# A change to a kernel

A Trainium2 kernel in raw Bass. Each change is traced through the code before it is run; then its result is given, and at the end why.

## The inputs

From the reference program:

~~~python
D_MODEL = 1024
BATCH = 1
SEQ = 2048
DEPTH = 1
N_META = 16
RWKV_WIDTH = D_MODEL // 2
HEAD_DIM = 64
RWKV_HEADS = RWKV_WIDTH // HEAD_DIM
W_LORA = 64
A_LORA = 64
G_LORA = 128
RWKV_PROJ = 3 * RWKV_WIDTH + W_LORA + A_LORA + G_LORA
RWKV_SPLITS = [RWKV_WIDTH, 2 * RWKV_WIDTH, 3 * RWKV_WIDTH, 3 * RWKV_WIDTH + W_LORA, 3 * RWKV_WIDTH + W_LORA + A_LORA]
GN_EPS = 64e-5
S5_WIDTH = D_MODEL // 2
S5_GROUP = 16
S5_GROUPS = S5_WIDTH // S5_GROUP
S5_STATE = 64
N_BRANCH = 2
PROJ_WIDTH = RWKV_PROJ + S5_WIDTH + N_BRANCH * D_MODEL
D_FF = 2816
CONV_W = 3
RMS_EPS = 1e-6
kernel_name = "rwkv7_s5_gated_hybrid_block"
~~~

The reference program's inputs, by name, type and shape:

~~~text
x: float32 [1, 2048, 1024]
meta_tokens: float32 [16, 1024]
norm_mix_pre: float32 [1, 1024]
norm_mix_post: float32 [1, 1024]
w_in: float32 [1, 1024, 4352]
rwkv_shift_mu: float32 [1, 1792]
rwkv_w0: float32 [1, 512]
rwkv_w_up: float32 [1, 64, 512]
rwkv_a0: float32 [1, 512]
rwkv_a_up: float32 [1, 64, 512]
rwkv_g_up: float32 [1, 128, 512]
rwkv_k_k: float32 [1, 512]
rwkv_k_a: float32 [1, 512]
rwkv_r_k: float32 [1, 8, 64]
rwkv_ln_gain: float32 [1, 512]
rwkv_ln_bias: float32 [1, 512]
rwkv_w_branch: float32 [1, 512, 1024]
s5_lambda_re: float32 [1, 32, 64]
s5_lambda_im: float32 [1, 32, 64]
s5_log_dt: float32 [1, 32]
s5_b_re: float32 [1, 32, 64, 16]
s5_b_im: float32 [1, 32, 64, 16]
s5_c_re: float32 [1, 32, 16, 64]
s5_c_im: float32 [1, 32, 16, 64]
s5_d: float32 [1, 512]
s5_w_glu: float32 [1, 512, 2048]
w_out: float32 [1, 1024, 1024]
norm_ffn_pre: float32 [1, 1024]
norm_ffn_post: float32 [1, 1024]
ffn_w_up: float32 [1, 1024, 5632]
ffn_conv_w: float32 [1, 3, 2816]
ffn_conv_b: float32 [1, 2816]
ffn_w_down: float32 [1, 2816, 1024]
~~~

## The kernel

This version passes the check below. Parts that the changes do not touch are left out, as marked.

~~~python
import math
from contextlib import ExitStack
import concourse.bass as bass
from concourse import mybir
F32 = mybir.dt.float32
F32R = mybir.dt.float32r
BF16 = mybir.dt.bfloat16
ALU = mybir.AluOpType
ACT = mybir.ActivationFunctionType
P = 128
D_MODEL, SEQ, N_META = 1024, 2048, 16
T = N_META + SEQ
# ... lines 13 to 57 left out
def norm_in_projection(nc, name, sems, psum, src, gain_rows, x_hi, x_lo, weight, consts, w_tiles, mu, s5_small, s5_bc, s5_tab, s5_u, s5_y, rwkv_out, gate_out, ident, pre):
# ... lines 59 to 61 left out
    (small_loaded, act_small, small_ready, setup_own, setup_done, toep_zeroed, bc_loaded, b_products, b_ready, out_products, out_built,
     in_products, in_built, cs_products, cs_built, rho_copied, kernel_done, kernel_copied, skip_made, kernel_ready, e_turned, e_ready, tab_stored) = sems(name + "_tab", [
        "small_loaded", "act_small", "small_ready", "setup_own", "setup_done", "toep_zeroed", "bc_loaded", "b_products", "b_ready", "out_products",
        "out_built", "in_products", "in_built", "cs_products", "cs_built", "rho_copied", "kernel_done", "kernel_copied", "skip_made", "kernel_ready",
# ... lines 66 to 76 left out
    FIRST_BUILD, ONE_BUILD = 3, 6
    TAB_DMAS = 1 + C
    with ExitStack() as ctx:
# ... lines 80 to 116 left out
        unit, gains, _ = carve((3, D_MODEL), (D_MODEL,), (D_MODEL // 2,))
        squares = area[:, 4 * D_MODEL:4 * D_MODEL + D_MODEL // 2].bitcast(BF16)
        rows = (pre[:, 0:D_MODEL], pre[:, D_MODEL:2 * D_MODEL], fine[:].rearrange("p j g f -> p (j g f)")[:, 0:D_MODEL],
                coarse[:].rearrange("p j g f -> p (j g f)")[:, 0:D_MODEL])
        ROWS, UNITS, TURNS = 4, 3, 2
        ROW_TILES = [(t, t * P, min(P, T - t * P)) for t in range(-(-T // P))]
        N_ROW_TILES = len(ROW_TILES)
        def turned_ps(t, n):
            s = t % TURNS
            return psum[:, 4 + 2 * s:6 + 2 * s, :].rearrange("p b (k t) -> p (b k) t", k=4)[:, :, 0:n]
        y_t = pre[:, 0:2 * TWO * N].rearrange("p (s g c) -> p s g c", s=2, g=TWO)
        first_raw = (weight[:], mixed[:, 1, 0:KD * P].rearrange("p (k c) -> p k c", k=KD))
        with nc.Block() as block:
            @block.sync
            def _(sp):
                for buffer, source in consts:
                    sp.dma_start(buffer, source).then_inc(consts_loaded, 16)
                for m in range(SLOTS):
                    sp.dma_start(first_raw[m], w_tiles[m]).then_inc(weight_loaded, 16)
                sp.wait_ge(consts_loaded, 32)
        block = ctx.enter_context(nc.Block())
        TILES = M_S5 + M_RWKV + M_GATE
        LAST = TILES // 2 - 1
        S5_END, RWKV_END = M_S5 // 2, (M_S5 + M_RWKV) // 2
        UNROLLED = S5_END + 1
        WIDTHS = (416, 416, 416, 408, 408)
        NB = len(WIDTHS)
        STARTS = [sum(WIDTHS[:n]) for n in range(NB)]
        block_of = lambda n: slice(STARTS[n], STARTS[n] + WIDTHS[n])
        TABLES_AT, INJECT_AT, OUTPUT_AT = 3, 1, 3
        PRODUCT_BANKS, Y_BANK = (0, 1, 2, 3, 7), 6
        FIRST_RWKV, FIRST_GATE = M_S5, M_S5 + M_RWKV
        FIRST_SETS = 3 * KD
        FIRST_BANKS = 4
        FIRST_PRODUCTS = 2 * NB
        TURNED_BEFORE = 5
        MATMULS_BETWEEN = 9
        first_bank = lambda j: j % FIRST_BANKS
        row_tiles_of = lambda n: -(-(STARTS[n] + WIDTHS[n]) // P)
        def tile_loop(eng, body, after_rwkv=None):
            for i in range(1, UNROLLED):
                for v in range(SLOTS):
                    body(2 * i + v, i, v, "s5" if i < S5_END else "rwkv")
            with eng.Fori(UNROLLED, RWKV_END) as i:
                for v in range(SLOTS):
                    body(2 * i + v, i, v, "rwkv")
            if after_rwkv:
                after_rwkv()
            with eng.Fori(RWKV_END, LAST) as i:
                for v in range(SLOTS):
                    body(2 * i + v, i, v, "gate")
            for v in range(SLOTS):
                body(2 * LAST + v, LAST, v, "gate")
        def builds_of(m):
# ... lines 171 to 176 stand in the diff
        def _(sp):
            def load(m):
                if isinstance(m, int) and m >= TILES:
                    return
                sp.wait_ge(split_lo, m + SLOTS)
                sp.dma_start(weight[:], w_tiles[bass.ds(m, 1)].rearrange("o p k c -> p (o k) c")).then_inc(weight_loaded, 16)
            def store_s5(m, v):
                sp.wait_ge(evacuated, m * NB + 2 * NB if m >= SLOTS else NB + FIRST_PRODUCTS - 1 + m)
                groups = P // S5_GROUP
                for a in range(S5_CHUNK):
                    dst = s5_u[a * S5_GROUP:(a + 1) * S5_GROUP, m * groups:(m + 1) * groups, :].rearrange("h g c -> g h c")
                    sp.dma_start(dst, mixed[:, v, a * S5_CHUNKS:(a + 1) * S5_CHUNKS]).then_inc(s5_stored[v], 16)
            def store_rwkv(m, v):
                sp.wait_ge(mixed_ready, m + 1 + SLOTS - FIRST_RWKV)
                sp.dma_start(rwkv_out[bass.ds(m - FIRST_RWKV, 1)].rearrange("o p t -> p (o t)"), mixed[:, v, :]).then_inc(stored[v], 16)
            def store_gate(m, v):
                sp.wait_ge(evacuated, m * NB + 2 * NB)
                sp.dma_start(gate_out[bass.ds(m - FIRST_GATE, 1)].rearrange("o p t -> p (o t)"), mixed[:, v, :]).then_inc(stored[v], 16)
            def load_bc(k):
                if later(k):
                    sp.wait_ge(b_products, 4 * k)
                    sp.wait_ge(out_products, 4 * k)
                sp.dma_start(bc, s5_bc[bass.ds(k, 1)].rearrange("o p x g h -> p (o x) g h")).then_inc(bc_loaded, 16)
            def store_tables(k):
                sp.wait_ge(e_ready, k + 1)
                sp.wait_ge(kernel_ready, k + 1)
                for a in range(C):
                    sp.dma_start(s5_tab[bass.ds(2 * k, TWO), a * H:(a + 1) * H, TAB_OWN + a * H:TAB_ALL].rearrange("g h x -> h g x"),
                                 kernel_t[0:H, :, 0:P - a * H]).then_inc(tab_stored, 16)
                sp.dma_start(s5_tab[bass.ds(2 * k, TWO), :, 0:TAB_OWN].rearrange("g p x -> p g x"), stage).then_inc(tab_stored, 16)
            def load_group(g, w):
                if isinstance(g, int) and g >= G:
                    return
                if not isinstance(g, int) or g >= TWO:
                    sp.wait_ge(y_done, g)
                sp.dma_start(tab[:, w], s5_tab[bass.ds(g, 1)].rearrange("o p x -> p (o x)")).then_inc(tab_loaded[w], 16)
                sp.dma_start(u[:, w], s5_u[:, bass.ds(g, 1), :].rearrange("p o c -> p (o c)")).then_inc(u_loaded[w], 16)
            def store_y(t, v, w):
                sp.wait_ge(y_ready, 2 * t + 1 + w + TWO)
                for a in range(C):
                    dst = s5_y[:, bass.ds(2 * H * t + H * w, H), a, :].rearrange("n h c -> h n c")
                    sp.dma_start(dst, y_t[a * H:(a + 1) * H, v, w, :].rearrange("h (n c) -> h n c", n=N_BLOCKS)).then_inc(y_stored[v], 16)
            for v in range(SLOTS):
                sp.sem_inc(stored[v], 16)
                sp.sem_inc(y_stored[v], 16)
            for t, at, n in ROW_TILES:
                if t >= ROWS:
                    sp.wait_ge(unit_ready, t - ROWS + 1)
                sp.dma_start(rows[t % ROWS][0:n], src[at:at + n, :]).then_inc(rows_loaded[t % ROWS], 16)
                if t == 0:
                    sp.dma_start(gains, gain_rows).then_inc(gain_loaded, 16)
            sp.dma_start(given[:], s5_small).then_inc(small_loaded, 16)
            load(2)
            sp.wait_ge(pad_ready, 1)
            load_bc(0)
            sp.dma_start(s5_tab[:, :, TAB_OWN:TAB_ALL].rearrange("g p x -> p g x"), pre[:, 0:P].unsqueeze(1).broadcast_to([P, G, P])).then_inc(toep_zeroed, 16)
            sp.wait_ge(toep_zeroed, 16)
            store_s5(0, 0)
            load(3)
            store_s5(1, 1)
            def tile(m, i, v, kind):
# ... lines 238 to 251 stand in the diff
                    t = m - FIRST_GATE
                    load_group(2 * t + 2, 0)
                    load_group(2 * t + 3, 1)
                    store_y(t, v, 0)
                    store_gate(m, v)
                    if not (isinstance(m, int) and m == TILES - 1):
                        store_y(t, v, 1)
            def scan_begins():
                sp.wait_ge(tab_stored, 16 * TAB_DMAS * BUILDS)
                for v in range(SLOTS):
                    sp.wait_ge(s5_stored[v], 16 * S5_CHUNK * S5_END)
                for w in range(TWO):
                    load_group(w, w)
                store_rwkv(FIRST_GATE - 1, 1)
            tile_loop(sp, tile, scan_begins)
            sp.wait_ge(stored[0], 16 * (M_RWKV + M_GATE) // 2 + 16)
            sp.wait_ge(y_stored[0], 16 * TWO * C * BUILDS // 2 + 16)
        @block.tensor
        def _(pe):
            pe.sem_inc(products_done, SLOTS * NB)
            pe.sem_inc(y_done, 1)
            def turn(t, at, n):
                pe.wait_ge(unit_ready, t + 1)
                if t >= TURNS:
                    pe.wait_ge(lo_ready, t - TURNS + 1)
                for k in range(KD):
                    mm = nc.tensor.transpose(turned_ps(t, n)[:, k, :], unit[0:n, t % UNITS, k * P:(k + 1) * P], ident[0:n, 0:n])
                mm.then_inc(turned, 1)
            def first_tiles(at, end):
                for at in range(at, min(end, FIRST_PRODUCTS * FIRST_SETS)):
                    j, k, q = at // FIRST_SETS, at % FIRST_SETS // 3, at % 3
                    m, n = j % SLOTS, j // SLOTS
                    if at % FIRST_SETS == 0:
                        pe.wait_ge(lo_ready, row_tiles_of(n))
                        pe.wait_ge(split_lo, m + 1 + SLOTS)
                        if j >= FIRST_BANKS:
                            pe.wait_ge(evacuated, NB + j - FIRST_BANKS + 1)
                    w, x = ((w_hi, x_hi), (w_hi, x_lo), (w_lo, x_hi))[q]
                    mm = nc.tensor.matmul(psum[:, first_bank(j), 0:WIDTHS[n]], w[:, m, k, :], x[:, k, block_of(n)], start=(k == 0 and q == 0), stop=(k == KD - 1 and q == 2))
                    if at % FIRST_SETS == FIRST_SETS - 1:
                        mm.then_inc(products_done, 1)
            for row_tile in ROW_TILES[:TURNED_BEFORE]:
                turn(*row_tile)
            for row_tile in ROW_TILES[TURNED_BEFORE:]:
                c = row_tile[0] - TURNED_BEFORE
                first_tiles(c * MATMULS_BETWEEN, (c + 1) * MATMULS_BETWEEN)
                turn(*row_tile)
            first_tiles((N_ROW_TILES - TURNED_BEFORE) * MATMULS_BETWEEN, FIRST_PRODUCTS * FIRST_SETS)
            def tables(k):
                pe.wait_ge(b_ready, 2 * k + 2)
                pe.wait_ge(out_built, 2 * k + 2)
                if later(k):
                    pe.wait_ge(kernel_copied, k)
                for g in range(TWO):
                    mm = nc.tensor.matmul(psum[0:H, 4, g * P:(g + 1) * P], b_s[:, g, :], out_1[:, g, 0:C * H], start=True, stop=True)
                mm.then_inc(kernel_done, 1)
                pe.wait_ge(in_built, 2 * k + 2)
                if later(k):
                    pe.wait_ge(e_ready, k)
                for g in range(TWO):
                    for j, table in enumerate((in_1, in_2)):
                        mm = nc.tensor.transpose(psum[:, 5, (2 * g + j) * P:(2 * g + j + 1) * P], table[:, g, :], ident)
                mm.then_inc(e_turned, 1)
# ... lines 315 to 328 left out
            def tile(m, i, v, kind):
# ... lines 330 to 332 left out
                for n in range(NB):
                    for k, place in builds_of(m) if kind != "gate" else ():
                        if n == place:
                            tables(k)
                    if kind == "gate" and n == INJECT_AT:
                        inject(2 * t, 0, t)
                    if kind == "gate" and n == OUTPUT_AT:
                        outputs(2 * t, 0)
                        inject(2 * t + 1, 1, t)
                    pe.wait_ge(evacuated, NB + FIRST_PRODUCTS - (n == 0) if isinstance(m, int) and m == SLOTS else m * NB + n + 1)
# ... lines 343 to 347 left out
                if kind == "gate":
# ... lines 349 to 351 left out
        def _(act):
# ... lines 353 to 356 left out
            def split(m, v):
                if isinstance(m, int) and m >= TILES:
                    return
                act.wait_ge(weight_loaded, 16 * m + 16)
                act.wait_ge(products_done, SLOTS * NB + FIRST_PRODUCTS - 1 if isinstance(m, int) and m == SLOTS else (m + 1) * NB)
# ... lines 362 to 381 left out
                nc.scalar.activation(by_place(m, n), psum[:, first_bank(j), 0:WIDTHS[n]].rearrange("p (c a) -> p c a", a=S5_CHUNK), ACT.Copy).then_inc(evacuated, 1)
            def setup_begins():
                act.wait_ge(pad_ready, 1)
                act.wait_ge(small_loaded, 16)
                nc.scalar.activation(dt, log_dt, ACT.Exp).then_inc(act_small, 1)
            def setup_goes_on():
                act.wait_ge(small_ready, 1)
                nc.scalar.activation(mag, rate, ACT.Exp).then_inc(act_small, 1)
                nc.scalar.activation(rho[:], rate, ACT.Exp, scale=float(C)).then_inc(act_small, 1)
            def setup_ends():
                act.wait_ge(small_ready, 2)
                nc.scalar.activation(sine, angle, ACT.Sin).then_inc(act_small, 1)
                nc.scalar.activation(cosine, quarter, ACT.Sin).then_inc(act_small, 1)
            def tables(k):
                act.wait_ge(e_turned, k + 1)
                if later(k):
                    act.wait_ge(tab_stored, 16 * TAB_DMAS * k)
                nc.scalar.activation(in_table, psum[:, 5, :].rearrange("p (g c) -> p g c", g=TWO), ACT.Copy).then_inc(e_ready, 1)
            def gelu(g, v, w):
                act.wait_ge(y_done, g + 2)
                nc.scalar.activation(y_t[:, v, w, :], psum[:, Y_BANK, 0:N], ACT.Gelu_apprx_tanh).then_inc(y_ready, 1)
            for m in range(SLOTS):
                split_first(m)
            for row_tile in ROW_TILES[:2]:
                statistics(*row_tile)
            for row_tile in ROW_TILES:
                for ahead in ROW_TILES[row_tile[0] + 2:row_tile[0] + 3]:
                    statistics(*ahead)
                high(*row_tile)
                if row_tile[0] in (8, 11, 14):
                    evacuate_first((row_tile[0] - 8) // 3)
            evacuate_first(3)
            setup_begins()
            evacuate_first(4)
            setup_goes_on()
            evacuate_first(5)
            setup_ends()
            for j in (6, 7):
                evacuate_first(j)
            split(2, 0)
            for j in (8, 9):
                evacuate_first(j)
            def tile(m, i, v, kind):
                split(m + 1, 1 - v)
                t = m - FIRST_GATE
                if kind == "s5":
                    if i:
                        act.wait_ge(s5_stored[v], 16 * S5_CHUNK * i)
                elif kind == "rwkv":
                    act.wait_ge(toep_zeroed, 16)
                    act.wait_ge(mixed_ready, m + SLOTS - FIRST_RWKV)
# ... lines 433 to 438 stand in the diff
                        nc.scalar.activation(by_place(m, n), done.rearrange("p (c a) -> p c a", a=S5_CHUNK), ACT.Copy).then_inc(evacuated, 1)
                    elif kind == "rwkv":
# ... lines 441 to 449 stand in the diff
                        gelu(2 * t, v, 0)
                if kind == "gate":
                    gelu(2 * t + 1, v, 1)
            tile_loop(act, tile)
        @block.vector
        def _(dve):
            V = nc.vector
            V.memset(eps[:], RMS_EPS).then_inc(eps_ready, 1)
            dve.sem_inc(split_lo, SLOTS)
            dve.sem_inc(mixed_ready, SLOTS)
            dve.sem_inc(inject_used, 1)
            def split(m, v):
                if isinstance(m, int) and m >= TILES:
                    return
                dve.wait_ge(split_hi, m + 1)
                V.tensor_tensor(w_lo[:, v], weight[:], w_hi[:, v].bitcast(F32), ALU.subtract).then_inc(split_lo, 1)
            for m in range(SLOTS):
                dve.wait_ge(split_hi, m + 1)
                V.tensor_tensor(w_lo[:, m], first_raw[m], w_hi[:, m].bitcast(F32), ALU.subtract).then_inc(split_lo, 1)
            dve.wait_ge(gain_loaded, 16)
            def normalize(t, at, n):
                s = t % ROWS
                dve.wait_ge(std_ready, t + 1)
                V.reciprocal(stat[0:n, s, 2:3], stat[0:n, s, 1:2]).then_inc(rstd_ready, 1)
                dve.wait_ge(rstd_ready, t + 1)
                if t >= UNITS:
                    dve.wait_ge(turned, t - UNITS + 1)
                V.scalar_tensor_tensor(unit[0:n, t % UNITS, :], rows[s][0:n], stat[0:n, s, 2:3], gains[0:n, :],
                                       ALU.mult, ALU.mult).then_inc(unit_ready, 1)
            def low(t, at, n):
                dve.wait_ge(hi_ready, t + 1)
                V.tensor_tensor(x_lo[:, :, at:at + n], turned_ps(t, n), x_hi[:, :, at:at + n].bitcast(F32), ALU.subtract).then_inc(lo_ready, 1)
            for row_tile in ROW_TILES[:2]:
                normalize(*row_tile)
            for row_tile in ROW_TILES:
                for ahead in ROW_TILES[row_tile[0] + 2:row_tile[0] + 3]:
                    normalize(*ahead)
                low(*row_tile)
            dve.wait_ge(turned, N_ROW_TILES)
            V.memset(pre[:, 0:P], 0.0).then_inc(pad_ready, 1)
            own = Count(setup_own)
            def settle():
                dve.wait_ge(setup_own, own.n)
            def tt(out, a, b, op):
                own(V.tensor_tensor(out, a, b, op))
            def ts(out, a, s1, s2, op0, op1=None):
                own(V.tensor_scalar(out, a, s1, s2, op0, op1) if op1 is not None else V.tensor_scalar(out, a, s1, None, op0))
            def complex_product(out_re, out_im, a_re, a_im, b_re, b_im, s, t):
                tt(out_re, a_re, b_re, ALU.mult)
                tt(s, a_im, b_im, ALU.mult)
# ... lines 500 to 552 left out
                settle()
                tt(coef_re, coef_re, t0, ALU.add)
                tt(coef_im, coef_im, t1, ALU.subtract)
                settle()
                tt(coef_re, coef_re, den, ALU.mult)
                tt(coef_im, coef_im, den, ALU.mult)
                settle()
            def setup_columns():
                LO, HI = slice(0, P // 2), slice(P // 2, P)
                own(V.tensor_copy(pw_1[LO], pw_re[LO]))
                ts(pw_1[HI], pw_im[HI], -1.0, None, ALU.mult)
                own(V.tensor_copy(pw_2[LO], pw_im[LO]))
                own(V.tensor_copy(pw_2[HI], pw_re[HI]))
                own(V.tensor_copy(q_1[LO], coef_re[LO]))
                own(V.tensor_copy(q_1[HI], coef_im[HI]))
                own(V.tensor_copy(q_2[LO], coef_im[LO]))
                ts(q_2[HI], coef_re[HI], -1.0, None, ALU.mult)
                for tau in range(C):
                    own(V.tensor_copy(pw_ft[:, 0, tau, :], pw_re[:, C - 1 - tau, :]))
                    own(V.tensor_copy(pw_ft[:, 1, tau, :], pw_im[:, C - 1 - tau, :]))
                settle()
            def setup_factors():
                own(V.tensor_copy(phase[:, 0, :], cosine))
                own(V.tensor_copy(phase[:, 1, :], sine))
                settle()
                def square_phase(at):
                    r, i, r2, i2 = (phase[:, (at + j) % 4, :] for j in range(4))
                    complex_product(r2, i2, r, i, r, i, t0, t1)
                    return (at + 2) % 4
                at = 0
                for _ in range(3):
                    at = square_phase(at)
                for table, length in ((fine, FINE), (coarse, COARSE)):
                    own(V.memset(table[:, 0, :, 0:1], 1.0))
                    own(V.memset(table[:, 1, :, 0:1], 0.0))
                    settle()
                    n = 1
                    while n < length:
                        m = min(n, length - n)
                        by = lambda j: phase[:, at + j, :].unsqueeze(2).broadcast_to([P, G, m])
                        complex_product(table[:, 0, :, n:n + m], table[:, 1, :, n:n + m], table[:, 0, :, 0:m], table[:, 1, :, 0:m], by(0), by(1),
                                        turn_1[:, :, 0:m], turn_2[:, :, 0:m])
                        if not (table is coarse and 2 * n >= length):
                            at = square_phase(at)
                        n += m
                settle()
            def tables(k):
                gs = bass.ds(2 * k, TWO)
                mult, sub, add = ALU.mult, ALU.subtract, ALU.add
                dve.wait_ge(bc_loaded, 16 * k + 16)
                over_h = lambda q: q[:, gs].unsqueeze(2).broadcast_to([P, TWO, H])
                if later(k):
                    dve.wait_ge(kernel_done, k)
                V.tensor_tensor(b_s, b_re, over_h(q_1), mult).then_inc(b_products, 1)
                V.tensor_tensor(b_t[:, 0], b_im, over_h(q_2), mult).then_inc(b_products, 1)
                V.tensor_tensor(b_x, b_re, over_h(q_2), mult).then_inc(b_products, 1)
                V.tensor_tensor(b_t[:, 1], b_im, over_h(q_1), mult).then_inc(b_products, 1)
                if later(k):
                    dve.wait_ge(tab_stored, 16 * TAB_DMAS * k)
                wide = [P, TWO, J, H]
                by_j = lambda x: x.unsqueeze(2).broadcast_to(wide)
                by_h = lambda x: x[:, :, gs].rearrange("p j g -> p g j").unsqueeze(3).broadcast_to(wide)
                jh = lambda x: x.rearrange("p g (j h) -> p g j h", h=H)
                tmp_of = lambda x, n, **kw: x[:, 0:TWO * n]
                short = lambda x: x[:, 0:TWO * J * H].rearrange("p (g j h) -> p g j h", g=TWO, h=H)
                V.tensor_tensor(jh(out_1), by_j(c_re), by_h(pw_1), mult).then_inc(out_products, 1)
                V.tensor_tensor(short(tmp_1), by_j(c_im), by_h(pw_2), mult).then_inc(out_products, 1)
                V.tensor_tensor(jh(out_2), by_j(c_re), by_h(pw_2), mult).then_inc(out_products, 1)
                V.tensor_tensor(short(tmp_2), by_j(c_im), by_h(pw_1), mult).then_inc(out_products, 1)
                dve.wait_ge(b_products, 4 * k + 4)
                V.tensor_tensor(b_s, b_s, b_t[:, 0], sub).then_inc(b_ready, 1)
                V.scalar_tensor_tensor(b_x, b_x, -1.0, b_t[:, 1], mult, sub).then_inc(b_ready, 1)
                dve.wait_ge(out_products, 4 * k + 4)
                V.tensor_tensor(jh(out_1), jh(out_1), short(tmp_1), sub).then_inc(out_built, 1)
                V.scalar_tensor_tensor(jh(out_2), jh(out_2), -1.0, short(tmp_2), mult, sub).then_inc(out_built, 1)
                dve.wait_ge(b_ready, 2 * k + 2)
                if later(k):
                    dve.wait_ge(e_turned, k)
                full = [P, TWO, C, H]
                ah = lambda x: x.rearrange("p g (a h) -> p g a h", h=H)
                over_a = lambda x: x.unsqueeze(2).broadcast_to(full)
                power = lambda j: pw_ft[:, j, :, gs].rearrange("p a g -> p g a").unsqueeze(3).broadcast_to(full)
                V.tensor_tensor(ah(in_1), over_a(b_s), power(0), mult).then_inc(in_products, 1)
                V.tensor_tensor(ah(in_t1), over_a(b_x), power(1), mult).then_inc(in_products, 1)
                V.tensor_tensor(ah(in_2), over_a(b_s), power(1), mult).then_inc(in_products, 1)
                V.tensor_tensor(ah(in_t2), over_a(b_x), power(0), mult).then_inc(in_products, 1)
                dve.wait_ge(in_products, 4 * k + 4)
                V.tensor_tensor(in_1, in_1, in_t1, add).then_inc(in_built, 1)
                V.tensor_tensor(in_2, in_2, in_t2, sub).then_inc(in_built, 1)
                dve.wait_ge(out_built, 2 * k + 2)
                grid = [P, TWO, COARSE, FINE]
                kf = lambda x: x.rearrange("p g (k f) -> p g k f", f=FINE)
                kf_tmp = lambda x: x.rearrange("p (g k f) -> p g k f", g=TWO, f=FINE)
                by_k = lambda j: coarse[:, j, gs, :].unsqueeze(3).broadcast_to(grid)
                by_f = lambda j: fine[:, j, gs, :].unsqueeze(2).broadcast_to(grid)
                V.tensor_tensor(kf(cos_b), by_k(0), by_f(0), mult).then_inc(cs_products, 1)
                V.tensor_tensor(kf_tmp(tmp_1), by_k(1), by_f(1), mult).then_inc(cs_products, 1)
                V.tensor_tensor(kf(sin_b), by_k(1), by_f(0), mult).then_inc(cs_products, 1)
                V.tensor_tensor(kf_tmp(tmp_2), by_k(0), by_f(1), mult).then_inc(cs_products, 1)
                V.tensor_copy(rho_b, rho[:, gs].unsqueeze(2)).then_inc(rho_copied, 1)
                dve.wait_ge(cs_products, 4 * k + 4)
                V.tensor_tensor(kf(cos_b), kf(cos_b), kf_tmp(tmp_1), sub).then_inc(cs_built, 1)
                V.tensor_tensor(kf(sin_b), kf(sin_b), kf_tmp(tmp_2), add).then_inc(cs_built, 1)
                dve.wait_ge(kernel_done, k + 1)
                V.tensor_copy(kernel_t[0:H], psum[0:H, 4, 0:TWO * P].rearrange("h (g c) -> h g c", g=TWO)).then_inc(kernel_copied, 1)
                diagonal = b_t[0:H, 0]
                V.tensor_tensor(diagonal, ident[0:H, 0:H].unsqueeze(1).broadcast_to([H, TWO, H]), skip[0:H, gs].unsqueeze(2).broadcast_to([H, TWO, H]), mult).then_inc(skip_made, 1)
                dve.wait_ge(kernel_copied, k + 1)
                dve.wait_ge(skip_made, k + 1)
                dve.wait_ge(cs_built, 2 * k + 2)
                dve.wait_ge(rho_copied, k + 1)
                V.tensor_tensor(kernel_t[0:H, :, 0:H], kernel_t[0:H, :, 0:H], diagonal, add).then_inc(kernel_ready, 1)
            def scan(g, w):
                row = tab[:, w]
                cos_g, sin_g = row[:, TAB[3][0]:TAB[3][0] + N], row[:, TAB[4][0]:TAB[4][0] + N]
                dve.wait_ge(injected, g + 1)
                V.tensor_tensor(drive, cos_g, psum[:, 4, 0:N], ALU.mult).then_inc(driven, 1)
                V.tensor_tensor(drive_b, sin_g, psum[:, 5, 0:N], ALU.mult).then_inc(inject_used, 1)
                dve.wait_ge(driven, g + 1)
                dve.wait_ge(inject_used, g + 2)
                V.tensor_tensor(drive, drive, drive_b, ALU.add).then_inc(summed, 1)
                dve.wait_ge(summed, g + 1)
                V.tensor_tensor_scan(z, row[:, TAB[5][0]:TAB[5][0] + 1].broadcast_to([P, N]), drive, 0.0, ALU.mult, ALU.add).then_inc(scanned, 1)
                dve.wait_ge(scanned, g + 1)
                dve.wait_ge(y_done, g + 1)
                V.tensor_tensor(part_c[:, 1:], cos_g, z, ALU.mult).then_inc(state_ready, 1)
                V.tensor_tensor(part_s[:, 1:], sin_g, z, ALU.mult).then_inc(state_ready, 1)
            setup_powers()
            setup_columns()
            split(2, 0)
# ... lines 683 to 689 stand in the diff
                    dve.wait_ge(evacuated, (m + 2) * NB)
                    dve.wait_ge(s5_stored[v], 16 * S5_CHUNK * S5_END)
                    dve.wait_ge(stored[v], 16 * (i - S5_END) + 16)
                    V.tensor_tensor(mixed[:, v, :], pre[:, 1:1 + T], pre[:, 2:2 + T], ALU.subtract).then_inc(difference_ready, 1)
                    dve.wait_ge(difference_ready, r + 1)
                    V.scalar_tensor_tensor(mixed[:, v, :], mixed[:, v, :], mu[:, bass.ds(r, 1)], pre[:, 2:2 + T],
                                           ALU.mult, ALU.add).then_inc(mixed_ready, 1)
                if kind == "gate":
                    t = m - FIRST_GATE
                    scan(2 * t, 0)
                    scan(2 * t + 1, 1)
            def scan_begins():
                dve.wait_ge(tab_stored, 16 * TAB_DMAS * BUILDS)
                V.memset(part_c[:, 0:1], 0.0).then_inc(starts_cleared, 1)
                V.memset(part_s[:, 0:1], 0.0).then_inc(starts_cleared, 1)
                dve.wait_ge(starts_cleared, 2)
            tile_loop(dve, tile, scan_begins)
    def store_last_y(sp):
        for a in range(C):
            dst = s5_y[:, (G - 1) * H:G * H, a, :].rearrange("n h c -> h n c")
            sp.dma_start(dst, y_t[a * H:(a + 1) * H, 1, 1, :].rearrange("h (n c) -> h n c", n=N_BLOCKS)).then_inc(y_stored[1], 16)
    return store_last_y, ((stored[1], 16 * (M_RWKV + M_GATE) // 2 + 16), (y_stored[1], 16 * TWO * C * BUILDS // 2 + 16))
def rwkv_prepare(nc, name, sems, psum, proj, lora, cols, prep, bonus_out, gate_out, chunk_decay, store_last_y, stores_under_way, last_roles_stored):
    (loaded, ups_loaded, low_loaded, lora_ready, constants_ready, zeroed, ones_ready,
     w_summed, a_summed, g_summed, norm_summed, bonus_summed,
     sig_ready, a_ready, gate_ready, kk_squared, decay_exp, grow_exp, chunk_copied, norm_log,
     scanned, factor_ready, key_ready, role_k, role_r, norm_capped, norm_inverted, kk_normed,
     shifted, role_a, kk_a, role_b, rk_ready, bonus_ready, roles_stored, bonus_stored, gate_stored) = sems(name, [
         ("loaded", 3), "ups_loaded", ("low_loaded", 2), "lora_ready", "constants_ready", "zeroed", "ones_ready",
         "w_summed", "a_summed", "g_summed", "norm_summed", "bonus_summed",
         "sig_ready", "a_ready", "gate_ready", "kk_squared", "decay_exp", "grow_exp", "chunk_copied", "norm_log",
         "scanned", "factor_ready", "key_ready", "role_k", "role_r", "norm_capped", "norm_inverted",
         "kk_normed", "shifted", "role_a", "kk_a", "role_b", "rk_ready", "bonus_ready", ("roles_stored", 2), ("bonus_stored", 3),
         ("gate_stored", 2)])
    DECAY = math.exp(-0.5)
    UNITS = 2 * PAIRS
    BLOCKS = 4
    SLOTS_3 = 3
    FIRST = (CHUNKS + 1) // 2
    SPAN = (N_META + (FIRST - 1) * CHUNK, T - N_META - (FIRST - 1) * CHUNK)
    START = (0, SPAN[0])
    WIDE = SPAN[0]
    with ExitStack() as ctx:
        sb = lambda n, shape, dt=F32: ctx.enter_context(nc.sbuf_tensor(f"{name}_{n}", shape, dt))
        ups = sb("ups", [P, 2, RWKV_WIDTH])
        low = sb("low", [P, 2, T])
        rkv = sb("rkv", [P, SLOTS_3, 3, WIDE])
        sig, a, bonus = (sb(n, [P, SLOTS_3, WIDE]) for n in ("sig", "a", "bonus"))
        cs, kk, work, gate, rk = (sb(n, [P, 2, WIDE]) for n in ("cs", "kk", "work", "gate", "rk"))
        mask = sb("mask", [P, T])
        heads = sb("heads", [P, P])
# ... lines 741 to 752 left out
        def _(sp):
# ... lines 754 to 765 left out
            for s, j, h, n in units():
                sp.wait_ge(gate_ready, s + 1)
                sp.dma_start(gate_out[j][:, tokens(h)], gate[:, h, 0:n]).then_inc(gate_stored[h], 16)
# ... lines 769 to 825 left out
        def _(act):
# ... lines 827 to 851 left out
            def gate_step(s, j, h, n):
# ... lines 853 to 855 left out
                A.activation(blocks(gate[:, h, 0:n]), banks_of("g", n), ACT.Copy).then_inc(gate_ready, 1)
# ... lines 857 to 943 left out
def rwkv_chunks(nc, name, sems, psum, prep, v_dram, chunk_decay, masks_dram, bonus_dram, gate_dram, cols, y_hi, y_lo, last_roles_stored, ident, next_loads):
    NC_, S = CHUNKS, CHUNK
    LANES, HALF = 2, S // 2
    GROUPS = (NC_ + 1) // LANES
    WIDE = LANES * S
# ... lines 949 to 957 left out
    with ExitStack() as ctx:
# ... lines 959 to 999 left out
        def unit(first, place=0):
            return psum[:, first:first + 2, place * WIDE:(place + 1) * WIDE]
# ... lines 1002 to 1007 left out
        def done(eng, sem, per, c):
            if not isinstance(c, int) or c > 0:
# ... lines 1010 to 1027 left out
        def _(sp):
            sp.dma_start(masks[:], masks_dram).then_inc(masks_loaded, 16)
            def tokens_of(g):
                return (0, N_META) if isinstance(g, int) and g == 0 else (g * WIDE + (N_META - WIDE), WIDE)
# ... lines 1032 to 1104 left out
        def _(pe):
# ... lines 1106 to 1116 left out
            def products(first, layout, parts, quads=ALL, place=0, across=False, begins=True, ends=True):
                for quad in quads:
                    for p, (in_layout, weights, moving) in enumerate(parts):
                        for b, i, h in QUADS[quad]:
                            inner = i if layout == HEADS else h
                            bank, at_ = (inner, b) if across or in_layout != layout else (b, inner)
                            at_ = place * WIDE + at_ * S
# ... lines 1124 to 1130 left out
            def turns(first, src, place=0):
                for b in range(2):
                    mm = T_.transpose(psum[:, first + b, place * WIDE:(place + 1) * WIDE], src(b), ident)
# ... lines 1134 to 1137 left out
            tok_of = lambda lane, place: lambda k: toks_held[:, lane, place, k, :]
# ... lines 1139 to 1141 left out
            def grams_of(lane, g):
                k = seen(g, lane)
                if lane == 0 or isinstance(g, int) and g == 0:
# ... lines 1145 to 1154 left out
            def gram_l(lane):
                products(YT_BANKS, SWAPPED, [(HEADS, pre_role(lane, ROLE_A), pre_role(lane, ROLE_B))], place=L_PLACE)
            def turn_toks(lane):
                for r, place in TOKS:
                    mm = turns(YT_BANKS, two_of(pre[:, r, lane]), place)
# ... lines 1160 to 1187 left out
            def main_w_state(g, lane):
                c = chunk_of(g, lane)
                if not isinstance(g, int) or g > 0 or lane == 1:
# ... lines 1191 to 1229 left out
            def levels(place, fill, count=LEVELS):
                for l in range(count):
                    for chain in (lx, xq, turn_x):
                        if chain is lx and l == 0:
                            continue
                        if l < count - 1 or chain is not turn_x:
                            for lane in place:
                                if chain is xq:
                                    xq(*place[lane], l, count - 1)
                                else:
                                    chain(*place[lane], l)
                        fill(l, chain)
            def step(g, mains, pres):
# ... lines 1243 to 1246 left out
                has_pb = not isinstance(g, int) or g >= 1
# ... lines 1248 to 1261 left out
                place = {lane: (lane, seen(n, lane)) for lane in pres}
# ... lines 1263 to 1277 left out
                turn_x1(*place[0])
# ... lines 1279 to 1281 left out
                lx(*place[0], 0)
                if has_a:
                    main_y_state(g, 0, toks_copied(1))
                turn_x1(*place[1])
                if has_a:
                    main_y_values(g, 0, ALL)
                lx(*place[1], 0)
# ... lines 1289 to 1317 left out
                levels(place, fill)
# ... lines 1319 to 1331 left out
        def _(dve):
# ... lines 1333 to 1393 left out
            def step(g, mains, pres):
# ... lines 1395 to 1397 left out
                has_pb = not isinstance(g, int) or g >= 1
# ... lines 1399 to 1441 left out
        def _(act):
# ... lines 1443 to 1490 left out
            def step(g, parity, mains, pres):
# ... lines 1492 to 1495 left out
                has_pb = not isinstance(g, int) or g >= 1
# ... lines 1497 to 1558 left out
        def _(pool):
# ... lines 1560 to 1586 left out
            def step(g, parity, mains, pres):
                if pres:
                    hold(g + 1, 0)
                if not isinstance(g, int) or g >= 1:
# ... lines 1591 to 1602 left out
def branch_mix(nc, block, name, sems, psum, buffers, ya_hi, ya_lo, a_first, yb_dram, w_tiles, gates, mix_out, weight, gate, raw_own, weight_loaded, gate_a_loaded,
# ... lines 1604 to 1612 left out
    with ExitStack() as ctx:
# ... lines 1614 to 1640 left out
        def _(sp):
# ... lines 1642 to 1647 left out
            def load_gate_a(m):
                sp.wait_ge(a_mixed, m * NB + NB)
                sp.dma_start(gate[:, 0, :], gates[bass.ds(m, 1)].rearrange("o p t -> p (o t)")).then_inc(gate_a_loaded, 16)
            def load_gate_b(m, h):
                cols = slice(h * (T // 2), (h + 1) * (T // 2))
                sp.wait_ge(mixed_ready, m * NB + (HALF + 1 if h == 0 else NB))
                sp.dma_start(gate[:, 1, cols], gates[bass.ds(m + KD, 1), :, cols].rearrange("o p t -> p (o t)")).then_inc(gate_b_loaded[h], 16)
# ... lines 1655 to 1728 left out
        def _(act):
            act.sem_inc(sig_ready, 3)
            def split(m, u):
                if isinstance(m, int) and m >= KD:
# ... lines 1733 to 1742 left out
            def tile(m, i, u):
                if isinstance(m, int) and m == 0:
# ... lines 1745 to 1747 left out
                for n in range(NB):
                    if isinstance(m, int) and m == 0 and n + 3 < N_BLOCKS:
# ... lines 1750 to 1753 left out
                    if isinstance(m, int) and m == KD - 1:
                        for k in NEXT_SPLITS.get(n, ()):
# ... lines 1756 to 1764 left out
        def _(dve):
# ... lines 1766 to 1769 left out
            def split(m, u):
                if isinstance(m, int) and m >= KD:
# ... lines 1772 to 1780 left out
            def tile(m, i, u):
                dve.wait_ge(stored[u], 16 * i + 16)
                dve.wait_ge(gate_a_loaded, 16 * m + 16)
                for n in range(NB):
                    cols = slice(STARTS[n], STARTS[n] + WIDTHS[n])
                    dve.wait_ge(a_done, (m + SLOTS) * NB + n + 1)
                    nc.vector.tensor_tensor(mixed[:, u, cols], psum[:, a_bank(u, n), 0:WIDTHS[n]], gate[:, 0, cols], ALU.mult).then_inc(a_mixed, 1)
                    if isinstance(m, int) and m == 0 and n < 3:
                        split_activations(n)
                split(m + 1, 1 - u)
                for n in range(NB):
                    cols = slice(STARTS[n], STARTS[n] + WIDTHS[n])
                    q = m * NB + n
                    if isinstance(m, int) and m == 0 and n + 3 < N_BLOCKS:
# ... lines 1795 to 1800 left out
                    nc.vector.tensor_tensor(sig[:, (u * NB + n) % 2, 0:WIDTHS[n]], sig[:, (u * NB + n) % 2, 0:WIDTHS[n]], gate[:, 1, cols], ALU.mult).then_inc(term_ready, 1)
# ... lines 1802 to 1804 left out
                    if isinstance(m, int) and m == KD - 1:
                        for k in NEXT_SPLITS.get(n, ()):
# ... lines 1807 to 1815 left out
def token_projection(nc, name, sems, psum, acts, first_col, w_dram, k_tiles, passes, gain, residual, out, out_first, meta_tile, next_norm=None, early=None, begun=None):
# ... lines 1817 to 1832 left out
    with ExitStack() as ctx:
# ... lines 1834 to 1865 left out
        def tiles(eng, ahead, body, part, first=0, with_last=True):
            def args(i, u):
                r = 2 * i + u
                if isinstance(r, int) and r >= TILES:
# ... lines 1870 to 1891 left out
        def _(sp):
            for u in range(SLOTS):
                sp.sem_inc(stored[u], 16)
            def load_acts(part, r, n, token):
                if not (begun and isinstance(r, int) and r == 1):
# ... lines 1897 to 1946 left out
            if next_norm:
# ... lines 1948 to 1950 left out
                for r in range(2, TILES):
# ... lines 1952 to 1956 left out
                    elif r >= 5 and ahead:
# ... lines 1958 to 2007 left out
        def _(act):
# ... lines 2009 to 2011 left out
            for part in range(passes):
                def split(s, r, u, i, n, token):
                    if n == P and early and isinstance(s, int) and s == 0:
                        act.wait_ge(early_acts, 16)
                    elif n == P:
# ... lines 2017 to 2019 left out
                    act.wait_ge(k_done, s * k_tiles if not isinstance(s, int) or s > 1 else k_tiles)
# ... lines 2021 to 2065 left out
        def _(dve):
# ... lines 2067 to 2077 left out
            for part in range(passes):
# ... lines 2079 to 2081 left out
                def finish(s, r, u, i, n, token):
# ... lines 2083 to 2103 left out
                    if next_norm:
# ... lines 2105 to 2110 left out
                        if not isinstance(r, int) or r > 0:
# ... lines 2112 to 2142 left out
def ffn_up(nc, name, sems, psum, x_space, x_raw, w_raw, w_sets, x_rest, x_sums, conv_w, conv_b, hidden_out, ahead):
# ... lines 2144 to 2150 left out
    with ExitStack() as ctx:
# ... lines 2152 to 2321 left out
        def _(act):
            def high(g, q):
                step, part = q // 2, q % 2
                started = isinstance(g, int) and g == 0
# ... lines 2326 to 2330 left out
            def x_high(phase, op):
# ... lines 2332 to 2334 left out
                elif op not in QUARTER:
# ... lines 2336 to 2413 left out
        def _(dve):
# ... lines 2415 to 2418 left out
            def weight_sum(g, which):
                started = isinstance(g, int) and g == 0
                for part in range(2):
# ... lines 2422 to 2424 left out
                    elif which == 1:
# ... lines 2426 to 2429 left out
                    elif which == 2:
# ... lines 2431 to 2557 left out
def hybrid_block(nc, ins, out):
# ... lines 2559 to 2572 left out
    with ExitStack() as ctx:
        in_use = []
        def sems(prefix, names):
# ... lines 2576 to 2578 left out
            return [new(n) if isinstance(n, str) else [new(f"{n[0]}{j}") for j in range(n[1])] for n in names]
# ... lines 2580 to 2710 left out
def kernel(**inputs):
# ... lines 2712 to 2716 left out
    ins = {name: nc.dram_tensor(f"in_{name}", a.shape, F32, kind="ExternalInput").ap() for name, a in arrays.items()}
    out = nc.dram_tensor("out_h", [SEQ, D_MODEL], F32, kind="ExternalOutput").ap()
# ... lines 2719 to 2721 left out
~~~

## The check

Each version is built for the chip and then run in the instruction-level simulator with its race detector on. The run must end, and the outputs must be finite and agree with the reference within bounds. A version can fail by a data race, a semaphore race, a deadlock, NaN or inf, wrong values, a read of memory that it has not written, or a refusal by the build. The simulator fills memory that was never written with NaN and refuses most reads of bytes that still belong to an earlier tile.

## Change 1, to the kernel above

~~~diff
--- before.py
+++ after.py
@@ -171,6 +171,10 @@
             if isinstance(m, int) and m < ONE_BUILD:
                 return {3: ((0, 3),), 4: ((1, 2),), 5: ((2, 1), (3, 4))}.get(m, ())
             return ((m - 2, TABLES_AT),)
+        def formed_in(m):
+            if isinstance(m, int) and m < ONE_BUILD:
+                return {3: (0,), 4: (1, 2), 5: (3,)}.get(m, ())
+            return (m - 2,)
         def later(k):
             return not isinstance(k, int) or k > 0
         @block.sync
@@ -238,14 +242,21 @@
                 unrolled = isinstance(m, int) and m < ONE_BUILD
                 if kind != "gate" and not unrolled:
                     load_bc(m - 2)
+                if unrolled and m == 5:
+                    load_bc(3)
+                    store_tables(2)
                 load(m + 2)
+                if unrolled and m in (3, 4):
+                    load_bc(m - 2)
                 if kind == "rwkv" and (not isinstance(m, int) or m > FIRST_RWKV):
                     store_rwkv(m - 1, 1 - v)
                 if kind != "gate":
-                    for k, _ in builds_of(m):
-                        store_tables(k)
-                        if unrolled and k < 3:
-                            load_bc(k + 1)
+                    if not unrolled:
+                        store_tables(m - 2)
+                    elif m >= 3:
+                        store_tables({3: 0, 4: 1, 5: 3}[m])
+                    if unrolled and m == 4:
+                        load_bc(2)
                 if kind == "s5":
                     store_s5(m, v)
                 if kind == "gate":
@@ -433,6 +444,9 @@
                 else:
                     act.wait_ge(stored[v], 16 * (i - S5_END) + 16)
                 for n in range(NB):
+                    for k, place in builds_of(m) if kind != "gate" else ():
+                        if n == place:
+                            tables(k)
                     act.wait_ge(products_done, (m + SLOTS) * NB + n + 1)
                     done = psum[:, PRODUCT_BANKS[n], 0:WIDTHS[n]]
                     if kind == "s5":
@@ -441,9 +455,6 @@
                         nc.scalar.activation(pre[:, 2 + STARTS[n]:2 + STARTS[n] + WIDTHS[n]], done, ACT.Copy).then_inc(evacuated, 1)
                     else:
                         nc.scalar.activation(mixed[:, v, block_of(n)], done, ACT.Sigmoid).then_inc(evacuated, 1)
-                    for k, place in builds_of(m) if kind != "gate" else ():
-                        if n == place:
-                            tables(k)
                     if kind == "gate" and n == OUTPUT_AT:
                         act.wait_ge(y_stored[v], 16 * TWO * C * (i - RWKV_END) + 16)
                         act.wait_ge(mixed_ready, SLOTS + M_RWKV)
@@ -683,7 +694,7 @@
             setup_factors()
             def tile(m, i, v, kind):
                 split(m + 1, 1 - v)
-                for k, _ in builds_of(m) if kind != "gate" else ():
+                for k in formed_in(m) if kind != "gate" else ():
                     tables(k)
                 if kind == "rwkv":
                     r = m - FIRST_RWKV
~~~

### Trace

1. Hunks in order.
 - New `formed_in(m)`: 3→(0,), 4→(1, 2), 5→(3,), nothing for the unrolled m = 2, otherwise (m-2,).
 - SP tile: moves `load_bc` and `store_tables` around; touches `bc`, `bc_loaded`, `tab_stored`, `stage`, `kernel_t`.
 - ACT tile: `tables(k)` moves from after to before the evacuation of block n; touches PSUM bank 5, `e_ready`, `stage`.
 - The removal in ACT is the other half of that move.
 - DVE tile: loops over `formed_in(m)` instead of `builds_of(m)`, so build 2 moves from tile 5 to tile 4.

2. Sizes. `M_S5` = 512/128 = 4, `RWKV_PROJ` = 1792 gives 14 rwkv tiles, and the gate width 2048 gives 16. So `S5_END` = 2, `UNROLLED` = 3, and RWKV begins at m = 4. The unrolled tiles are m = 2..5. The rolled loop runs m = 6..17 with k = 4..15. `formed_in` and `builds_of` both cover k = 0..15 once each, in rising order. That part agrees.

3. Does forming build 2 in tile 4 on DVE deadlock? DVE tile 4 runs split(5), tables(1), tables(2), then the mix of tile 4. tables(2) waits `dve.wait_ge(kernel_done, k + 1)` = 3, raised by PE at m = 5, n = 1. PE block (5,0) waits `m * NB + n + 1` = 26, which is the evacuation of (4,0), and split(5) precedes the tables on DVE. PE `tables(2)` then waits `b_ready` 6, `out_built` 6, `kernel_copied` 2, `in_built` 6 and `e_ready` 2. The last comes from ACT tables(1) in tile 4. None of these needs ACT to enter the block loop of tile 5. The head lines of PE's `tile` (330-332) are left out. On the printed lines the chain moves.

4. Can ACT tile 5 hold PE? ACT there runs split(6), which waits `weight_loaded` 112, from `load(6)` in SP tile 4. That load waits `split_lo` 8, which is split(5). ACT then waits `mixed_ready` 5+2-4 = 3, the mix of tile 4, which follows DVE tables(2). By step 3 tables(2) needs only PE, so the mix arrives. The cycle does not close.

5. ACT's earlier `tables(k)`. At place n, PE issues `tables(k)` before its matmul of block n, so ACT's `e_turned` wait needs earlier PE work plus DVE's tables, not that matmul. From tile 3 on, the `evacuated` wait of PE's block n of tile m needs only block n of tile m-1. For m = 4, n = 2, ACT has evacuated blocks 0 and 1, and PE reaches `tables(1)` without block 2. Bank 5 is read after `e_turned`, and PE's next write to it waits `e_ready` k. `act.wait_ge(tab_stored, 16 * TAB_DMAS * k)` still guards `stage`. This move is ordered.

6. SP's loads of `bc`, run by hand.
 - Prologue: `load_bc(0)`.
 - m = 2: neither `m in (3, 4)` nor `m == 5`; no load.
 - m = 3: `load_bc(m - 2)` = `load_bc(1)`; then `store_tables(0)`.
 - m = 4: `load_bc(m - 2)` = `load_bc(2)`; then `store_tables(1)`; then `if unrolled and m == 4:` `load_bc(2)` again.
 - m = 5: `load_bc(3)`, `store_tables(2)`, `load(7)`, ..., `store_tables(3)`.
 - m = 6 onward: `load_bc(m - 2)` = 4, 5, ...
 
 Question: is one of the two loads at m = 4 excluded? The first guard is `unrolled and m in (3, 4)`, true at 4. The second is `unrolled and m == 4` inside `kind != "gate"`, and m = 4 is "rwkv". Both run. Before the change, `k < 3` gave 1, 2 and 3 once each.

7. What orders the second `load_bc(2)`? Its own waits are `b_products` 8 and `out_products` 8, meaning the products of tables(0) and tables(1). Both were already met for the first copy. Between the two, SP only waits `e_ready` 2 and `kernel_ready` 2, both from build 1. SP never waits on `bc_loaded`, and no DVE step before `kernel_ready` 2 waits for 48. So no printed wait puts the first copy's completion before the second copy's write to the same `bc`. The Trainium skill's DMA page says two DMAs through the same engine are not ordered, and that a completion semaphore is the only ordering available.

8. The reader. DVE tables(2) waits `bc_loaded` 16*2+16 = 48, which the first copy alone can satisfy (0, 1, 2 → 48). After `kernel_ready` 2 the DVE goes straight to `V.tensor_tensor(b_s, b_re, over_h(q_1), mult)` and the three other `b_` products. Their operands come from the loaded `bc`; the carving of `b_re` and `c_re` is in left-out lines, but `load_bc`'s guard on `b_products` and `out_products` shows that both product groups read it. At the same point SP, released by that same `kernel_ready` 2, issues nine table stores and then the second `load_bc(2)`. Its write to `bc` and DVE's reads for build 2 are unordered: `b_products` 12 is what would show those reads finished, and the second copy waits only for 8. Does DVE's `tab_stored` 288 wait order anything here? It orders the stores before the out products, but not the extra load, which has its own semaphore. The race stays open.

9. The same bytes coming from DRAM does not remove the unordered write. A race detector works on accesses rather than on values.

10. Semaphore consequence. The second copy adds 16, so `bc_loaded` reaches 64 after loads 0, 1, 2, 2. DVE tables(3) waits `16 * 3 + 16` = 64, and the duplicate can meet it before `load_bc(3)` lands. From then on every build is one load ahead of its data: tables(k) can start while `load_bc(k)` is writing. Also, the wait for 48 can be met by increments of either copy if both are in flight, which is the hazard the skill's DMA page describes for two DMAs sharing one semaphore. So a semaphore race exists too, and stale `bc` could give wrong tables from build 3 on.

11. Remaining places. SP tile 5: `load_bc(3)` waits `b_products` 12 and `out_products` 12, reached by DVE tables(2) in tile 4. `store_tables(2)` waits `e_ready` 3 and `kernel_ready` 3, which ACT at (5,1) and DVE in tile 4 supply. `load(7)` waits `split_lo` 9, from split(6) at DVE tile 5. DVE tables(3) waits `tab_stored` 432, supplied by `store_tables(2)`. ACT tables(3) at n = 4 waits the same. `store_tables` runs 0, 1, 2, 3 and then m-2, so `TAB_DMAS * BUILDS` still balances. No hang appears here.

12. Weighing. The build has nothing to refuse, since no new operand or buffer is introduced. No deadlock shows. The fault is the doubled `load_bc(2)` in tile 4. Its write to `bc` meets the first copy's write and DVE's build 2 reads with no order between them, and this holds on every schedule. The ambiguous `bc_loaded` count is the close second, because the increments follow the data. Wrong tables would come only after that. The forecast is a data race on `bc`.

Verdict before the run: it fails with a data race (chance of passing: 4 in 100).

### Result

The version failed with a data race.

~~~text
RaceCondition: Single-core race (core 0)
WRITE(proj_area) without proper synchronization with prior op READ(proj_area) which is DVE instruction #287, but this WRITE is only synchronized with DVE instructions through #286.
Prior Instruction I-3625 : DVE TensorTensor wait:S[proj_tab_rho_copied]>=1 out=[dt.float32@proj_area_set+4546:[[4816, 16], [128, 2], [1, 16]]] in=[dt.float32@proj_area_set+4546:[[4816, 16], [128, 2], [1, 16]], dt.float32@proj_area_set+2370:[[4816, 16], [1, 32]]] op=AluOpType.add  update:S[proj_tab_kernel_ready]++1
Current Instruction I-3631 : DVE TensorTensor out=[dt.float32@proj_area_set+2370:[[4816, 128], [1, 32]]] in=[dt.float32@proj_area_set+2210:[[4816, 128], [1, 32]], dt.float32@proj_q_2_set+2:[[32, 128], [1, 2], [0, 16]]] op=AluOpType.mult  update:S[proj_tab_b_products]++1
~~~

## Trying a fix

The prior line's DVE #287 is the kernel_ready add of tables(0): it waits rho_copied 1 and reads diagonal, b_t[0:H, 0], at proj_area 2370. The current line, with q_2 at offset 2 = 2k, is tables(1)'s product into b_t[:, 0]; its ordering reaches only #286. Formerly load_bc(1) followed store_tables(0), whose kernel_ready 1 wait reached DVE through bc_loaded 32. The load_bc(m - 2) added before store_tables breaks that chain in tiles 3 and 4; load_bc(3) before store_tables(2) does likewise in tile 5. DVE must wait kernel_ready k before overwriting b_t, which keeps the early loads. Steps 6 to 10 found a separate fault: tile 4 loads build 2 twice. The later copy goes, so load k again brings bc_loaded to 16 * k + 16.

~~~diff
--- before.py
+++ after.py
@@ -256,6 +256,4 @@
                     elif m >= 3:
                         store_tables({3: 0, 4: 1, 5: 3}[m])
-                    if unrolled and m == 4:
-                        load_bc(2)
                 if kind == "s5":
                     store_s5(m, v)
@@ -615,4 +613,5 @@
                 if later(k):
                     dve.wait_ge(kernel_done, k)
+                    dve.wait_ge(kernel_ready, k)
                 V.tensor_tensor(b_s, b_re, over_h(q_1), mult).then_inc(b_products, 1)
                 V.tensor_tensor(b_t[:, 0], b_im, over_h(q_2), mult).then_inc(b_products, 1)
~~~

The new wait covers the diagonal's read before b_t is overwritten, in every later build. It counts adds that DVE has already issued, so it cannot deadlock. The other b_ buffers are covered by kernel_done and DVE's own waits; the out and in products by tab_stored and e_turned. One load per build restores the counts. The remaining risk is a hang or race in the moved ACT and SP steps that rests on left-out lines. Chance of passing: 87 in 100.

The patched version passed the check.

The pass confirms that the two hunks together clear the check; neither was tested alone, and the patched version was not run on a chip. The wait cures the ordering fault and keeps the early loads; only the duplicate load goes. It also holds the `b_s` product, which does not need it. It could stand just before the `b_t[:, 0]` product. From build 4 on, the rolled loop's loads already carried this order.

## Why change 1 failed

The rule that decides the case is the check's: both instructions are DVE's, and the detector does not count program order between two DVE compute instructions as synchronization. A DVE write over bytes that an earlier DVE instruction reads needs a wait that covers that read's completion, direct or through a chain of other waits, or an explicit drain between them.

`kernel_done` is raised before the add and does not cover it.

On a chip this pair is likely harmless: VectorE is strict FIFO by the Trainium skill's PSUM page, and `split(5)` and the `b_s` product stand between read and write. Not run.

The trace in hindsight. The outcome was reached by a wrong cause. Step 12, "The fault is the doubled `load_bc(2)`", is false for this result. Step 6 listed `load_bc(1)` ahead of `store_tables(0)`, but no step asked what the old order had protected.

Step 8, "`b_products` 12 is what would show those reads finished", is false: the `c_re` and `c_im` reads also need `out_products` 12.

The doubled load of steps 6 to 10 is real in the code, but no run reported it; the patched version drops it, so `bc_loaded` 64 again needs `load_bc(3)`. Step 4, "By step 3 tables(2) needs only PE", is false: DVE's tables(2) also waits `bc_loaded` 48 and `tab_stored` 288 from SP, and the second rests on ACT's tables(1) in tile 4. Neither needs ACT's tile 5, so the conclusion of that step does not change.

Steps 3 and 8 leaned on left-out lines. The first result did not settle the no-hang finding of steps 3, 4 and 11; the patched version ran to its end with the moved steps in place, which agrees with that finding and with step 5.

To carry over. When a load is moved ahead of a store that waits on a semaphore, list every scratch reuse that the old order protected through the load's own semaphore, including a reuse by two instructions of one engine such as `diagonal` and `b_t[:, 0]`.
